# A change to a kernel

A Trainium2 kernel in raw Bass. Each change is traced through the code before it is run; then its result is given, and at the end why.

## The inputs

From the reference program:

~~~python
D_MODEL = 1024
BATCH = 1
SEQ = 1024
DEPTH = 2
DEC_BATCH = 8
DEC_SEQ = 16
PAST_LEN = 256
CHUNK = 64
Q_BLOCK = 128
HEAD_DIM = 64
FOX_HEADS = 4
FOX_DIM = FOX_HEADS * HEAD_DIM
FORGET_BIAS_INIT = 3.0
MLA_HEADS = 8
MLA_NOPE = 64
MLA_ROPE = 32
MLA_V = 64
MLA_Q_RANK = 256
MLA_KV_RANK = 128
MLA_DIM = MLA_HEADS * MLA_V
ROPE_THETA = 10000.0
SWA_HEADS = 4
SWA_KV_HEADS = 2
SWA_DIM = SWA_HEADS * HEAD_DIM
WINDOW = 128
WINDOW_CHUNKS = WINDOW // CHUNK
REL_BUCKETS = 32
REL_MAX_DIST = 128
D_MIX = FOX_DIM + MLA_DIM + SWA_DIM
D_FF = 4 * D_MODEL
SPLIT_SIZES = (FOX_DIM, FOX_DIM, FOX_DIM, FOX_HEADS,
               MLA_Q_RANK, MLA_KV_RANK, MLA_ROPE,
               SWA_DIM, SWA_KV_HEADS * HEAD_DIM, SWA_KV_HEADS * HEAD_DIM)
D_IN = sum(SPLIT_SIZES)
NEG_INF = -1e30
EPS = 1e-6
kernel_name = 'hybrid_fox_mla_swa_stream_step'
_drawn_inputs = setup_inputs
def setup_inputs(seed: int = 0) -> dict:
    key = jax.random.key(seed)
    ks = jax.random.split(key, 23)
    nrm = lambda k, shape, scale=1.0: scale * jax.random.normal(k, shape, jnp.float32)
    swa_len = min(WINDOW, PAST_LEN)
    return {
        'x_prompt': nrm(ks[0], (BATCH, SEQ, D_MODEL)),
        'x_sample': nrm(ks[1], (DEC_BATCH, DEC_SEQ, D_MODEL)),
        'cache_fox_k': nrm(ks[2], (DEPTH, DEC_BATCH, PAST_LEN, FOX_HEADS, HEAD_DIM)),
        'cache_fox_v': nrm(ks[3], (DEPTH, DEC_BATCH, PAST_LEN, FOX_HEADS, HEAD_DIM)),
        'cache_fox_logf': jax.nn.log_sigmoid(FORGET_BIAS_INIT + nrm(ks[4], (DEPTH, DEC_BATCH, PAST_LEN, FOX_HEADS))),
        'cache_mla_ckv': nrm(ks[5], (DEPTH, DEC_BATCH, PAST_LEN, MLA_KV_RANK)),
        'cache_mla_krope': nrm(ks[6], (DEPTH, DEC_BATCH, PAST_LEN, MLA_ROPE)),
        'cache_swa_k': nrm(ks[7], (DEPTH, DEC_BATCH, swa_len, SWA_KV_HEADS, HEAD_DIM)),
        'cache_swa_v': nrm(ks[8], (DEPTH, DEC_BATCH, swa_len, SWA_KV_HEADS, HEAD_DIM)),
        'w_in': nrm(ks[9], (DEPTH, D_MODEL, D_IN), D_MODEL ** -0.5),
        'b_forget': FORGET_BIAS_INIT + nrm(ks[10], (DEPTH, FOX_HEADS), 0.5),
        'g_q_a': 1.0 + nrm(ks[11], (DEPTH, MLA_Q_RANK), 0.05),
        'w_uq': nrm(ks[12], (DEPTH, MLA_Q_RANK, MLA_HEADS * (MLA_NOPE + MLA_ROPE)), MLA_Q_RANK ** -0.5),
        'g_kv_a': 1.0 + nrm(ks[13], (DEPTH, MLA_KV_RANK), 0.05),
        'w_ukv': nrm(ks[14], (DEPTH, MLA_KV_RANK, MLA_HEADS * (MLA_NOPE + MLA_V)), MLA_KV_RANK ** -0.5),
        'swa_sinks': nrm(ks[15], (DEPTH, SWA_HEADS), 0.5),
        'w_out': nrm(ks[16], (DEPTH, D_MIX, D_MODEL), D_MIX ** -0.5),
        'g_attn': 1.0 + nrm(ks[17], (DEPTH, D_MODEL), 0.05),
        'g_mlp': 1.0 + nrm(ks[18], (DEPTH, D_MODEL), 0.05),
        'w_up': nrm(ks[19], (DEPTH, D_MODEL, D_FF), D_MODEL ** -0.5),
        'w_down': nrm(ks[20], (DEPTH, D_FF, D_MODEL), D_FF ** -0.5),
        'rel_bias': nrm(ks[21], (REL_BUCKETS, SWA_HEADS), 0.5),
        'g_final': 1.0 + nrm(ks[22], (D_MODEL,), 0.05),
    }
def setup_inputs(seed=0):
    import zlib
    import numpy as np
    out = dict(_drawn_inputs(seed))
    spreads = {}
    factors = {'g_q_a': 8.0, 'swa_sinks': 38.98}
    for name, (base, spread) in spreads.items():
        noise = np.random.default_rng([zlib.crc32(name.encode()), seed]).standard_normal(out[name].shape)
        drawn = base * np.exp(spread * noise) if base else spread * noise
        out[name] = __import__('jax').numpy.asarray(drawn.astype(out[name].dtype))
    for name, factor in factors.items():
        out[name] = (out[name] * factor).astype(out[name].dtype)
    return out
~~~

## The kernel

This version passes the check below. Parts that the changes do not touch are left out, as marked.

~~~python
from contextlib import ExitStack
import concourse.bass as bass
from concourse import mybir
ALU = mybir.AluOpType
ACT = mybir.ActivationFunctionType
AX_X = mybir.AxisListType.X
F32 = mybir.dt.float32
F32R = mybir.dt.float32r
BF16 = mybir.dt.bfloat16
P = 128
D = 1024
DEPTH = 2
NPT = 8
NT = NPT + 1
TOK = NT * P
KC = D // P
STREAMS, NEW = 8, 16
HD = 64
FOX_H, MLA_H, SWA_H = 4, 8, 4
ROPE, QR, KVR = 32, 256, 128
QK_M = HD + ROPE
QK_X = QK_M + 8
FF = 4 * D
NEG = -1e30
# ... lines 25 to 47 left out
HEADS = {"fox": FOX_H, "swa": SWA_H, "mla": MLA_H}
# ... lines 49 to 51 left out
def key_tiles(kind, t):
    return list(range(max(0, t - 1), t + 1)) if kind == "swa" else list(range(t + 1))
# ... lines 54 to 66 left out
for _t in range(NPT):
    _fox, _swa = tile_units("fox", _t), tile_units("swa", _t)
# ... lines 69 to 84 left out
NATTN, NCHUNK = len(ATTN), _chunks
UNIT_OF = {a: u for u, a in ATTN.items()}
GROUPS = []
for _u in ATTN:
    if UNITS[_u][3] == 1 and UNITS[_u][2] % 2:
        GROUPS[-1].append(_u)
    else:
        GROUPS.append([_u])
GROUP_OF = {_u: g for g, us in enumerate(GROUPS) for _u in us}
TILE_END = [sum(1 for us in GROUPS if UNITS[us[0]][1] <= _t) for _t in range(NPT)]
# ... lines 95 to 102 left out
def group_ending(u):
    return GROUP_OF[u] if u in GROUP_OF and GROUPS[GROUP_OF[u]][-1] == u else None
ITEMS = [("mla", s) for s in range(STREAMS)] + [("swa", p) for p in range(4)] + [("fox", p) for p in range(4)]
KINDS = ("mla", "swa", "fox")
FIRST = {kind: ITEMS.index((kind, 0)) for kind in KINDS}
NI = len(ITEMS)
# ... lines 109 to 115 stand in the diff
    def __init__(self, sem, per_layer, before=0):
        self.sem, self.per_layer, self.before = sem, per_layer, before
    def at(self, layer, k):
        return layer * self.per_layer + (k + self.before)
class Chain:
    def __init__(self, eng, steps, layer):
        self.eng, self.steps, self.layer, self.k = eng, steps, layer, 0
    def link(self, ins):
        self.k += 1
        ins.then_inc(self.steps.sem, 1)
        self.eng.wait_ge(self.steps.sem, self.steps.at(self.layer, self.k))
    def close(self):
        assert self.k == self.steps.per_layer, (self.steps.sem, self.k)
def hybrid_step(nc, a, c, o):
    (y_p, y_s, fk_p, fv_p, lf_p, ckv_p, kr_p, sk_p, sv_p, fk_s, fv_s, lf_s, ckv_s, kr_s, sk_s, sv_s) = o
    with ExitStack() as ctx:
        first = 16512
        def at(name, offset, shape, dt=F32):
            return nc.alloc_sbuf_tensor_at(name, shape, dt, offset=first + offset)
        RING = 0
        RAW = RING + NSLOT * 8192
        HT = RAW + 2 * 4096
        Z = HT + 2 * KC * TOK * 4
# ... lines 139 to 164 left out
        one = keep("one", [P, 1])
# ... lines 166 to 168 left out
        sink_bc = keep("sink_bc", [P, SWA_H])
        nsink = keep("nsink", [P, SWA_H])
# ... lines 171 to 194 left out
        qpeS = at("qpeS", LATT + 4096, [P, STREAMS, MLA_H, NEW])
# ... lines 196 to 231 left out
        kTm = at("kTm", HT, [QK_X, MLA_H, NPT * P])
# ... lines 233 to 242 left out
        qtok = at("qtok", RING + 16384, [P, MLA_H, QK_M])
        ropet = at("ropet", RING + 19456, [P, 2, MLA_H, 16])
        wukv = at("wukv", RING + 20480, [P, MLA_H, 2, HD])
        qTm = [at(f"qTm{i}", RING + 24576 + i * 4096, [QK_X, MLA_H, P]) for i in range(2)]
        omixT = [at(f"omixT{i}", RING + 32768 + i * 4096, [P, KC, P]) for i in range(2)]
        wuq = at("wuq", RING + 40960, [P, 2, MLA_H * QK_M])
# ... lines 249 to 252 left out
        qzs = [at(f"qzs{i}", NRM + 8192 + i * 2048, [P, SWA_H, P]) for i in range(2)]
        fk_c = at("fk_c", HT, [P, STREAMS, 2, 256])
        fv_c = at("fv_c", HT + 16384, [P, STREAMS, 2, 256])
        tabS = at("tabS", HT + 32768, [P, 4, 256])
# ... lines 257 to 260 left out
        lb8 = at("lb8", HT + 41984, [P, 2, FOX_H, NEW])
        lbs = at("lbs", HT + 42496, [P, 2, STREAMS, FOX_H, NEW])
        bias_rows = at("bias_rows", HT + 46592, [P, 144])
        ckv_c = at("ckv_c", HT + 49152, [P, STREAMS, 2, KVR])
        kr_c = at("kr_c", HT + 57344, [P, STREAMS, 2, ROPE])
        sk_c = at("sk_c", HT + 59392, [P, STREAMS, 128])
        sv_c = at("sv_c", HT + 63488, [P, STREAMS, 128])
        lf_c = at("lf_c", HT + 67584, [P, STREAMS, 2, FOX_H])
# ... lines 269 to 273 left out
        wukT = at("wukT", RING + 28672, [HD, MLA_H, P])
        olT = at("olT", RING + 28672, [P, MLA_H, STREAMS, NEW])
        qbdf = at("qbdf", NRM, [P, 2, STREAMS, FOX_H, NEW])
        qlat = at("qlat", NRM + 14976, [P, STREAMS, MLA_H, NEW])
        qbds = at("qbds", LATT + 9216, [P, STREAMS, SWA_H, NEW])
        ps = ctx.enter_context(nc.psum_tensor("ps", [P, 8 * 512], F32))
        def bank(i, n=1):
            return ps[:, i * 512:(i + n) * 512]
        constA = at("constA", Z, [P, P])
        onehot = at("onehot", Z + 1024, [32, 384])
        relb = at("relb", Z + 2560, [32, SWA_H])
        relbb = at("relbb", Z + 2592, [32, SWA_H, P])
        skew = at("skew", Z + 4640, [P, SWA_H, 384])
# ... lines 287 to 291 left out
        skew_h = nc.dram_tensor("bias_skew_scratch", [P, SWA_H, 384], F32)
        def signal(name, per_layer, before=0):
            return Signal(ctx.enter_context(nc.semaphore(name)), per_layer, before)
        const_in = signal("const_in", 0)
        pro = signal("prologue_steps", 0)
        pro_tab = signal("prologue_bias_table", 0)
        pro_pool = signal("prologue_pool", 0)
        skew_out = signal("skew_out", 0)
# ... lines 300 to 319 left out
        kr_ok = signal("kr_rotated", 1)
        lf_neg = signal("forget_neg_abs", 1)
        lf_ln = signal("forget_ln", 1)
        lf_ok = signal("logf_done", 1)
# ... lines 324 to 329 stand in the diff
        kv_mm = signal("kv_product", 24)
        kv_dve = signal("kv_copied_dve", 12)
        kv_act = signal("kv_copied_act", 12)
        sc_mm = signal("scores_ready", len(UNITS))
        sm_done = signal("probs_ready", len(UNITS))
        max_done = signal("max_done", NATTN)
# ... lines 336 to 341 left out
        norm_ok = signal("probs_normalised", NATTN)
        pv_mm = signal("values_product", len(GROUPS))
        o_ev = signal("heads_out_done", len(GROUPS))
        mix_out = [signal(f"mix_out{i}", 16 * NPT // 2) for i in range(2)]
        cache_in = {"mla": signal("cache_mla_in", 16 * (3 + STREAMS)), "swa": signal("cache_swa_in", 16 * 10),
# ... lines 347 to 353 left out
        skt_mm = signal("cache_keys_transposed", NI)
        skt_ev = signal("cache_keysT_copied", NI)
        ssc = signal("stream_scores_ready", NI)
        smax = signal("stream_max_done", NI)
        sexp = signal("stream_probs_ready", NI)
        snorm = signal("stream_probs_normalised", NI)
        spt = signal("stream_probs_transposed", NI)
        spt_ev = signal("stream_probsT_copied", NI)
        spv = signal("stream_values_product", NI)
# ... lines 363 to 398 left out
        dve_chain = signal("dve_chain", DVE_CHAIN)
        pool_chain = signal("pool_chain", POOL_CHAIN)
        toks = [slice(t * P, (t + 1) * P) for t in range(NT)]
# ... lines 402 to 451 left out
        def copy_kv(copy, n):
            if n < 16:
                h, b, rows = kv_keys(n)
                return copy(kTm[0:HD, h, b * 512:(b + 1) * 512], bank(4 + n % 4)[rows, :])
# ... lines 456 to 467 left out
        def _(sp):
            def load(dst, src, sem):
                sp.dma_start(dst, src).then_inc(sem.sem, 16)
            for dst, src in ((relb, a["rel_bias"]), (onehot, c["onehot"]), (identF, c["ident"]), (constA, c["cmask"])):
                load(dst[:], src, const_in)
# ... lines 473 to 476 left out
            for name in ("11", "streams", "12", "22", "S1", "S2"):
                sp.sem_inc(a_out[name].sem, a_out[name].per_layer)
            for l in range(DEPTH):
                def piece(i, src):
                    sp.wait_ge(lo_done.sem, lo_done.at(l, i - 1))
                    w = src.shape[-1] * (src.shape[1] if len(src.shape) == 3 else 1)
                    dst = raw[i % 2][:, 0:w]
                    if len(src.shape) == 3:
                        dst = dst.rearrange("p (k n) -> p k n", k=src.shape[1])
                    load(dst, src, raw_in[i % 2])
                if l > 0:
                    sp.wait_ge(b_lo.sem, b_lo.at(l * NS, 0))
                load(g1_bc[:], a["g_attn"][l].unsqueeze(0).broadcast_to([P, D]), g1_in)
# ... lines 490 to 504 left out
                load(b_bc[:], a["b_forget"][l].unsqueeze(0).broadcast_to([P, FOX_H]), small_in)
                load(sink_bc[:], a["swa_sinks"][l].unsqueeze(0).broadcast_to([P, SWA_H]), small_in)
                for r in range(P // NEW):
                    h = r % SWA_H
                    load(sink_rows[r * NEW:(r + 1) * NEW, :],
                         a["swa_sinks"][l][h:h + 1].unsqueeze(0).broadcast_to([NEW, 1]), small_in)
# ... lines 511 to 513 left out
                load(gq_bc[:], a["g_q_a"][l].unsqueeze(0).broadcast_to([P, QR]), gains_in)
                load(gkv_bc[:], a["g_kv_a"][l].unsqueeze(0).broadcast_to([P, KVR]), gains_in)
# ... lines 516 to 519 left out
                load(kTm[QK_M:QK_X], c["mask_mla_k"].unsqueeze(1).broadcast_to([NPT, MLA_H, NPT * P]), tables_in)
                def query_mask(t):
                    load(qTm[t % 2][QK_M:QK_X], c["mask_mla_q"][t].unsqueeze(1).broadcast_to([NPT, MLA_H, P]), qmask_in)
# ... lines 523 to 525 left out
                sp.wait_ge(skew_out.sem, 16)
                load(bias8[:], bass.AP(skew_h, 127, [[SWA_H * 384 - 1, P], [384, SWA_H], [1, 256]]), tables_in)
# ... lines 528 to 534 left out
                load(kr_p[l, 0].rearrange("(t p) d -> p t d", p=P), zc[:, 0:NPT, 384:416], prep_out)
                load(kr_s[l].rearrange("s q d -> (s q) d"), zc[:, NPT, 384:416], prep_out)
                sp.wait_ge(lat_ok.sem, lat_ok.at(l, NT))
                load(ckv_p[l, 0].rearrange("(t p) d -> p t d", p=P), zc[:, 0:NPT, 256:384], prep_out)
                load(ckv_s[l].rearrange("s q d -> (s q) d"), zc[:, NPT, 256:384], prep_out)
# ... lines 540 to 545 stand in the diff
                    if t + 2 < NPT:
                        sp.wait_ge(qmask_in.sem, qmask_in.at(l, 16 * (t + 2)))
                        query_mask(t + 2)
                sp.wait_ge(max_done.sem, max_done.at(l, NFOX_SWA_END))
                for s in range(STREAMS):
                    load(ckv_c[:, s], a["cache_mla_ckv"][l, s].rearrange("(a p) d -> p a d", p=P), cache_in["mla"])
                load(kr_c[:].rearrange("p s a d -> p (s a) d"),
                     a["cache_mla_krope"][l].rearrange("s (a p) d -> p (s a) d", p=P), cache_in["mla"])
                load(lf_c[:].rearrange("p s a h -> p (s a) h"),
                     a["cache_fox_logf"][l].rearrange("s (a p) h -> p (s a) h", p=P), cache_in["mla"])
                load(winM_f[:], c["mask_window"], cache_in["mla"])
                for dst, src in ((sk_c, "cache_swa_k"), (sv_c, "cache_swa_v")):
                    load(dst[:], a[src][l].rearrange("s p h d -> p s (h d)"), cache_in["swa"])
                sp.wait_ge(sc_mm.sem, sc_mm.at(l, len(UNITS)))
                load(fk_c[:].rearrange("p s a n -> p (s a) n"),
                     a["cache_fox_k"][l].rearrange("s (a p) h d -> p (s a) (h d)", p=P), cache_in["fox"])
                sp.wait_ge(o_ev.sem, o_ev.at(l, len(GROUPS)))
                load(mix_d[NPT - 1], omixT[(NPT - 1) % 2][:].rearrange("p k n -> p (k n)"), mix_out[(NPT - 1) % 2])
                for half in range(2):
                    for h in range(SWA_H):
                        r0 = 64 * half + NEW * h
                        load(bias_rows[r0:r0 + NEW, :],
                             bass.AP(skew_h, h * 384 + 127, [[SWA_H * 384 - 1, NEW], [1, 144]]), cache_in["swa"])
                load(triU[:], c["tri"], cache_in["fox"])
                load(triN[:], c["tri_new"], cache_in["fox"])
                load(maskF_f[:], c["mask_fox_new"], cache_in["fox"])
                load(fv_c[:].rearrange("p s a n -> p (s a) n"),
                     a["cache_fox_v"][l].rearrange("s (a p) h d -> p (s a) (h d)", p=P), cache_in["fox"])
# ... lines 574 to 582 left out
                sp.wait_ge(spv.sem, spv.at(l, NI))
# ... lines 584 to 597 left out
                load(g2_bc[:], a["g_mlp"][l].unsqueeze(0).broadcast_to([P, D]), g2_in)
# ... lines 599 to 618 left out
                def store_hidden(name, s, src):
                    load(a_d[s, A_ROW[name]], src[:], a_out[name])
                def load_hidden(name, s):
                    T = l * NS + s
                    sp.wait_ge(a_out[name].sem, a_out[name].at(T, a_out[name].per_layer))
# ... lines 624 to 640 left out
                def up_turn(s, last):
# ... lines 642 to 664 left out
                    if last:
                        load_hidden("S2", 0)
                        load_hidden("S1", 0)
                        for i in range(2):
                            sp.wait_ge(xm_out[i].sem, xm_out[i].at(l, xm_out[i].per_layer))
# ... lines 670 to 729 left out
            for i in range(2):
                sp.wait_ge(stg_out[i].sem, stg_out[i].at(DEPTH - 1, stg_out[i].per_layer))
        @block.gpsimd
        def _(pool):
# ... lines 734 to 739 left out
            for l in range(DEPTH):
                chain = Chain(pool, pool_chain, l)
                def rsqrt(dst, ms, done):
                    chain.link(nc.gpsimd.tensor_tensor(dst, ms, epsc[:, 0:dst.shape[-1]], ALU.add))
# ... lines 744 to 766 left out
                for t in range(NPT):
                    if t >= 2:
                        pool.wait_ge(nb_mm.sem, nb_mm.at(l, t - 1))
                    nc.gpsimd.tensor_tensor(lb[t % 2][:], logf[:, t, :].unsqueeze(2).broadcast_to([P, FOX_H, P]),
                                            minus8[:].unsqueeze(2).broadcast_to([P, FOX_H, P]),
# ... lines 772 to 776 left out
                def pad_queries(dst, src, planes, t):
                    for r in range(2):
                        rows = slice(64 * r, 64 * r + 64)
                        last = nc.gpsimd.tensor_copy(dst[t % 2][rows, planes(r), :], src[rows, 0:2, toks[t]])
                    last.then_inc(qz_ok.sem, 1)
                def fox_planes(r):
                    return slice(r, FOX_H, 2)
                def swa_planes(r):
                    return slice(2 * r, 2 * r + 2)
# ... lines 786 to 793 left out
                pad_zeros(qzs, swa_planes)
                pad_queries(qzs, qkTs, swa_planes, 0)
                pad_queries(qzs, qkTs, swa_planes, 1)
                for t in range(2, NPT):
                    pool.wait_ge(sc_mm.sem, sc_mm.at(l, scores_behind("fox", t - 2)))
# ... lines 799 to 804 stand in the diff
                    i = u - 4
                    cols = quarter(i)
                    pool.wait_ge(t1_hi.sem, t1_hi.at(l, i + 1))
                    nc.gpsimd.tensor_tensor(hT_lo[:, 1, 0:4, cols], t1f[:], hT_hi[:, 1, 0:4, cols],
                                            ALU.subtract).then_inc(t1_lo.sem, 1)
# ... lines 810 to 880 left out
                chain.close()
# ... lines 882 to 889 left out
        def _(act):
            act.wait_ge(const_in.sem, 16 * 4)
            nc.scalar.copy(identB[:], identF[:])
            nc.scalar.copy(cmaskB[:], constA[:]).then_inc(pro.sem, 1)
            act.wait_ge(pro_pool.sem, 4)
            act.sem_inc(up_ev.sem, UP_EV)
            for l in range(DEPTH):
                chain = Chain(act, act_chain, l)
# ... lines 898 to 902 left out
                def square(t, src, scale, junk, out, done):
                    nc.scalar.activation(junk, src, ACT.Square, scale=scale, accum_out=out).then_inc(done.sem, 1)
# ... lines 905 to 951 left out
                        nc.scalar.copy(ffz[:, t, :], z[:, 256:260]).then_inc(z_ev.sem, 1)
                    else:
                        nc.scalar.copy(zc[:, t, :], z[:, 0:416]).then_inc(z_ev.sem, 1)
                norm1(0)
# ... lines 956 to 971 stand in the diff
                    if t + 2 < NT:
                        norm1(t + 2)
                    if t >= 1:
                        evac_z(t - 1)
# ... lines 976 to 981 left out
                for s in range(1, 4):
# ... lines 983 to 986 left out
                    for t in range(NT):
# ... lines 988 to 999 left out
                        if s == 3 and t == 5:
                            act.wait_ge(lf_neg.sem, lf_neg.at(l, 1))
                            chain.link(nc.scalar.activation(ff_l[:], ff_l[:], ACT.Exp))
                            nc.scalar.activation(ff_l[:], ff_l[:], ACT.Ln, bias=one[:, 0:1]).then_inc(lf_ln.sem, 1)
                for t in range(NT):
# ... lines 1005 to 1012 stand in the diff
                    act.wait_ge(kv_mm.sem, kv_mm.at(l, n + 1))
                    copy_kv(nc.scalar.copy, n).then_inc(kv_act.sem, 1)
                for i in range(len(UNITS) + LAG):
                    if i >= LAG_T and i - LAG_T < len(UNITS) and is_attn(i - LAG_T):
                        for ch, blocks in chunks_of(i - LAG_T):
                            if ch % 2:
                                act.wait_ge(pt_mm.sem, pt_mm.at(l, ch + 1))
                                if ch >= NPTB:
                                    act.wait_ge(pv_mm.sem, pv_mm.at(l, group_of_chunk(ch - NPTB) + 1))
                                w = len(blocks) * P
                                nc.scalar.copy(ptb[ch % NPTB][:, 0:w], bank(5)[:, 0:w]).then_inc(pt_act.sem, 1)
                    if i < len(UNITS):
# ... lines 1025 to 1030 left out
                        elif kind == "q2":
                            act.wait_ge(sc_mm.sem, sc_mm.at(l, i + 1))
                            nc.scalar.mul(qTm[t % 2][0:QK_M], S[0:QK_M, :].rearrange("p (h n) -> p h n", h=MLA_H),
                                          -SCALE_M if t < NPT else 1.0).then_inc(sm_done.sem, 1)
                        else:
# ... lines 1036 to 1038 left out
                            if kind == "swa":
# ... lines 1040 to 1047 left out
                    if i == len(UNITS) + 2:
                        act.wait_ge(wk_mm.sem, wk_mm.at(l, 1))
                        nc.scalar.copy(wukT[:], bank(0, 2)[0:HD, :].rearrange("p (h n) -> p h n", h=MLA_H)
                                       ).then_inc(wk_ev.sem, 1)
                    if i >= LAG and group_ending(i - LAG) is not None:
                        n = group_ending(i - LAG)
                        kind, t, h0, _ = UNITS[GROUPS[n][0]]
                        pairs = sum(UNITS[u][3] for u in GROUPS[n]) // 2
                        act.wait_ge(pv_mm.sem, pv_mm.at(l, n + 1))
                        if t >= 2 and n == TILE_END[t - 1]:
                            act.wait_ge(mix_out[t % 2].sem, mix_out[t % 2].at(l, 16 * (t // 2)))
                        c0 = {"fox": 0, "mla": 2, "swa": 6}[kind] + h0 // 2
# ... lines 1060 to 1067 left out
                act.wait_ge(cache_in["mla"].sem, cache_in["mla"].at(l, cache_in["mla"].per_layer))
                nc.scalar.copy(winM[:], winM_f[:]).then_inc(st_act.sem, 1)
                for i in range(NI + 3):
                    if i == 1:
                        act.wait_ge(st_q.sem, st_q.at(l, 1))
                    if i == FIRST["fox"]:
                        act.wait_ge(cache_in["fox"].sem, cache_in["fox"].at(l, cache_in["fox"].per_layer))
# ... lines 1075 to 1081 left out
                    if i < NI:
# ... lines 1083 to 1088 left out
                        elif ITEMS[i][0] == "swa":
                            nc.scalar.copy(kc[:, 0:256], kt[:, 0:256]).then_inc(skt_ev.sem, 1)
                        else:
                            nc.scalar.copy(kc[:, 0:256], kt[:, 0:256])
                            nc.scalar.copy(kc[0:ROPE, 256:512], kt[0:ROPE, 256:512]).then_inc(skt_ev.sem, 1)
                    if 1 <= i <= NI:
                        n = i - 1
                        kind = ITEMS[n][0]
                        c4 = (slice(None), n % 4, slice(0, 1))
# ... lines 1098 to 1160 left out
                def down_a_high(T, o, freed):
# ... lines 1162 to 1164 left out
                    act.wait_ge(a_in[name].sem, a_in[name].at(T, a_in[name].per_layer))
# ... lines 1166 to 1205 left out
                def up_turn(T, s, first, last):
# ... lines 1207 to 1210 left out
                    if first:
                        for i in range(2):
                            act.wait_ge(xm_out[i].sem, xm_out[i].at(l, xm_out[i].per_layer))
# ... lines 1214 to 1289 left out
        def _(dve):
# ... lines 1291 to 1293 left out
            nc.vector.tensor_copy(relbb[:], relb[:].unsqueeze(2).broadcast_to([32, SWA_H, P])).then_inc(pro_tab.sem, 1)
# ... lines 1295 to 1301 left out
            for l in range(DEPTH):
                chain = Chain(dve, dve_chain, l)
# ... lines 1304 to 1312 left out
                def hT_low(t, src, hi_sem, done):
# ... lines 1314 to 1318 left out
                def stg_copy(m):
                    dve.wait_ge(stg_tp.sem, stg_tp.at(l, m + 1))
                    src = bank(6 + m % 2).rearrange("p (k n) -> p k n", k=4)
                    if m < NT:
                        nc.vector.tensor_copy(qkTf[:, :, toks[m]], src).then_inc(stg_ev.sem, 1)
                    else:
                        nc.vector.tensor_copy(qkTs[:, :, toks[m - NT]], src[:, 0:3, :]).then_inc(stg_ev.sem, 1)
# ... lines 1326 to 1331 left out
                for t in range(NT + 2):
# ... lines 1333 to 1336 left out
                    if t >= 2:
                        if t == 2:
                            dve.wait_ge(skew_out.sem, 16)
# ... lines 1340 to 1346 left out
                dve.wait_ge(small_in.sem, small_in.at(l, small_in.per_layer))
# ... lines 1348 to 1364 left out
                dve.wait_ge(gains_in.sem, gains_in.at(l, gains_in.per_layer))
# ... lines 1366 to 1376 left out
                for t in range(NT):
# ... lines 1378 to 1381 left out
                    if t < NPT:
                        dve.wait_ge(nb_mm.sem, nb_mm.at(l, t + 1))
                        src = bank(2 + t % 2).rearrange("p (h n) -> p h n", h=FOX_H)
                        if t == 0:
                            nc.vector.tensor_copy(nb8[:, :, toks[0]], src).then_inc(nb_ok.sem, 1)
                        else:
                            dve.wait_ge(nb_ok.sem, nb_ok.at(l, t))
                            carry = nb8[:, :, t * P - 1:t * P].broadcast_to([P, FOX_H, P])
                            nc.vector.tensor_tensor(nb8[:, :, toks[t]], src, carry, ALU.add).then_inc(nb_ok.sem, 1)
# ... lines 1391 to 1395 left out
                for i in range(2):
                    dve.wait_ge(stg_out[i].sem, stg_out[i].at(l, stg_out[i].per_layer))
                dve.wait_ge(tables_in.sem, tables_in.at(l, tables_in.per_layer))
                chain.link(nc.vector.tensor_tensor(bias8[:], bias8[:], band[:].unsqueeze(1).broadcast_to([P, SWA_H, 256]),
                                                   ALU.add))
                for i in range(len(UNITS) + LAG):
                    if i >= LAG_T and i - LAG_T < len(UNITS) and is_attn(i - LAG_T):
                        for ch, blocks in chunks_of(i - LAG_T):
                            if ch % 2 == 0:
                                dve.wait_ge(pt_mm.sem, pt_mm.at(l, ch + 1))
                                if ch >= NPTB:
                                    dve.wait_ge(pv_mm.sem, pv_mm.at(l, group_of_chunk(ch - NPTB) + 1))
                                w = len(blocks) * P
                                nc.vector.tensor_copy(ptb[ch % NPTB][:, 0:w], bank(4)[:, 0:w]).then_inc(pt_dve.sem, 1)
                    if LAG_N <= i < len(UNITS) + LAG_N and is_attn(i - LAG_N):
# ... lines 1411 to 1415 left out
                        if kind == "swa":
                            chain.link(nc.vector.tensor_tensor(sums, sums, es[:, n % 4, 0:heads], ALU.add))
                        chain.link(nc.vector.reciprocal(inv, sums))
# ... lines 1419 to 1422 left out
                    if i < len(UNITS):
                        kind, t, h0, heads = UNITS[i]
                        S = bank(2 * (i % 2), 2)
                        if kind == "q1":
                            dve.wait_ge(sm_done.sem, sm_done.at(l, i + 1))
                            q1, q2 = qtok[:, :, HD:HD + 16], qtok[:, :, HD + 16:HD + 32]
                            cos = cs[:, t, 0, :].unsqueeze(1).broadcast_to([P, MLA_H, 16])
                            sin = cs[:, t, 1, :].unsqueeze(1).broadcast_to([P, MLA_H, 16])
                            nc.vector.tensor_tensor(ropet[:, 0], q1, sin, ALU.mult)
                            chain.link(nc.vector.tensor_tensor(ropet[:, 1], q2, sin, ALU.mult))
                            nc.vector.tensor_tensor(q1, q1, cos, ALU.mult)
                            chain.link(nc.vector.tensor_tensor(q2, q2, cos, ALU.mult))
                            nc.vector.tensor_tensor(q1, q1, ropet[:, 1], ALU.subtract)
                            nc.vector.tensor_tensor(q2, q2, ropet[:, 0], ALU.add).then_inc(rope_ok.sem, 1)
                        elif kind != "q2":
# ... lines 1438 to 1446 left out
                            else:
# ... lines 1448 to 1457 left out
                                else:
                                    chain.link(last)
                                    nc.vector.tensor_tensor(es[:, n % 4, 0:heads], nm, nsink[:, h0:h0 + heads],
                                                            ALU.subtract).then_inc(max_done.sem, 1)
                nc.vector.tensor_copy(qpeS[0:ROPE].rearrange("p s h q -> p h s q"),
                                      qTm[0][64:96].rearrange("p h (s q) -> p h s q", s=STREAMS)
                                      ).then_inc(st_q.sem, 1)
                def prepare(i):
                    new = slice(NPT * P, TOK)
# ... lines 1467 to 1474 stand in the diff
                        dve.wait_ge(cache_in["mla"].sem, cache_in["mla"].at(l, cache_in["mla"].per_layer))
                        for e in range(2):
                            nc.vector.tensor_scalar(lb8[:, e], logf[:, NPT, :].unsqueeze(2)
                                                    .broadcast_to([P, FOX_H, NEW]), -8.0, None, ALU.mult)
                            nc.vector.tensor_scalar(lbs[:, e], lf_c[:, :, e, :].unsqueeze(3)
                                                    .broadcast_to([P, STREAMS, FOX_H, NEW]), -8.0, None, ALU.mult)
                    if i in (6, 7):
                        for h in (0, 1) if i == 6 else (2, 3):
                            r, g = h % 2, h // 2
                            rows = slice(64 * r, 64 * r + 64)
                            nc.vector.tensor_copy(qbdf[rows, g, :, h, :],
                                                  qkTf[rows, g, new].rearrange("p (s q) -> p s q", s=STREAMS))
                            rows = slice(64 * g, 64 * g + 64)
                            last = nc.vector.tensor_copy(qbds[rows, :, h, :],
                                                         qkTs[rows, r, new].rearrange("p (s q) -> p s q", s=STREAMS))
# ... lines 1490 to 1492 left out
                nc.vector.tensor_copy(qlat[:].rearrange("p s h q -> p h s q"),
                                      bank(2, 2).rearrange("p (h s q) -> p h s q", h=MLA_H, s=STREAMS)
                                      ).then_inc(ql_ev.sem, 1)
                for i in range(NI + 3):
                    prepare(i)
                    if 2 <= i < NI + 2:
                        n = i - 2
                        kind = ITEMS[n][0]
                        c4 = (slice(None), n % 4, slice(0, 1))
                        w = 256 if kind == "swa" else 384
                        dve.wait_ge(sexp.sem, sexp.at(l, n + 1))
                        if kind == "swa":
                            chain.link(nc.vector.tensor_tensor(den[c4], den[c4], es[c4], ALU.add))
                        chain.link(nc.vector.reciprocal(rinv[c4], den[c4]))
                        nc.vector.tensor_scalar(pbufS[n % 3][:, 0:w], pbufS[n % 3][:, 0:w], rinv[c4], None,
                                                ALU.mult).then_inc(snorm.sem, 1)
                    if 1 <= i <= NI:
                        n = i - 1
                        kind, p = ITEMS[n]
                        c4 = (slice(None), n % 4, slice(0, 1))
                        dve.wait_ge(ssc.sem, ssc.at(l, n + 1))
                        if n >= 3:
# ... lines 1515 to 1528 stand in the diff
                                pbufS[n % 3][:, 0:256], S[:, 0:256], tabS[:, p, :], SCALE64, sink_rows[:, 0:1],
                                ALU.add, ALU.max, mx[c4]))
                        else:
                            chain.link(nc.vector.tensor_reduce(mx[c4], S[:, 0:384], AX_X, ALU.max))
                        nc.vector.tensor_scalar(negm[c4], mx[c4],
                                                {"fox": -SCALE64, "swa": -1.0, "mla": -SCALE_M}[kind], None,
                                                ALU.mult).then_inc(smax.sem, 1)
                    if 2 <= i < NI + 2:
                        n = i - 2
                        w = 256 if ITEMS[n][0] == "swa" else 384
# ... lines 1539 to 1724 left out
        def _(pe):
            pe.wait_ge(pro_tab.sem, 1)
            for h in range(SWA_H):
                last = pe.matmul(bank(4 + h)[:, 0:384], relbb[:, h, :], onehot[:], start=True, stop=True)
            last.then_inc(pro_tab.sem, 1)
            pe.wait_ge(pro.sem, 1)
# ... lines 1731 to 1737 left out
            for l in range(DEPTH):
                def transposes(out, src, h_sem, ready, done, free):
# ... lines 1740 to 1774 left out
                for n in range(4 * NT):
# ... lines 1776 to 1782 left out
                    elif l == 0:
                        pe.wait_ge(pro.sem, 2)
# ... lines 1785 to 1791 left out
                pe.wait_ge(gains_in.sem, gains_in.at(l, gains_in.per_layer))
                pe.wait_ge(kr_ok.sem, kr_ok.at(l, 1))
                for t in range(NT):
                    pe.wait_ge(lat_ok.sem, lat_ok.at(l, t + 1))
                    if t >= 2:
                        pe.wait_ge(kpe_ev.sem, kpe_ev.at(l, t - 1))
# ... lines 1798 to 1809 left out
                pe.wait_ge(tables_in.sem, tables_in.at(l, tables_in.per_layer))
                for n in range(24):
# ... lines 1812 to 1814 left out
                    if n < 16:
                        h, b, rows = kv_keys(n)
                        mm = pe.matmul(bank(4 + n % 4)[rows, :], wukv[:, h, 0, :], latT[:, 2, b * 512:(b + 1) * 512],
                                       start=True, stop=True)
                    else:
                        mm = pe.matmul(bank(4 + n % 4), latT[:, 2, toks[n - 16]], wukv[:, :, 1, :],
                                       start=True, stop=True)
                    mm.then_inc(kv_mm.sem, 1)
                pe.wait_ge(kpe_ev.sem, kpe_ev.at(l, NT))
# ... lines 1824 to 1826 left out
                def scores(u):
# ... lines 1828 to 1833 left out
                    if kind == "q1":
                        for b in range(2):
                            for k in range(2):
                                last = pe.matmul(S[:, b * 512:b * 512 + 384], latT[:, k, toks[t]],
# ... lines 1838 to 1840 left out
                    if kind == "q2":
                        pe.wait_ge(rope_ok.sem, rope_ok.at(l, t + 1))
                        for hh in range(MLA_H):
                            last = pe.transpose(S[0:QK_M, hh * P:(hh + 1) * P], qtok[:, hh, :], identF[:])
                        last.then_inc(sc_mm.sem, 1)
                        return
                    blocks = key_blocks(u)
# ... lines 1848 to 1853 stand in the diff
                    if kind == "swa" and h0 == 0:
                        pe.wait_ge(qz_ok.sem, qz_ok.at(l, t + 3 if t < 2 else 2 * t + 2))
                    for g in range(heads):
                        h, s0 = h0 + g, score_column(kind, t, g)
                        if kind == "fox":
                            q, keys, mask = qzf[t % 2][:, h, :], qkTf[:, 2 + h // 2, :], cmaskB
                        elif kind == "swa":
                            q, keys, mask = qzs[t % 2][:, h, :], qkTs[:, 2, :], None
                        else:
                            q, keys, mask = qTm[t % 2][:, h, :], kTm[:, h, :], None
# ... lines 1864 to 1871 left out
                def wuk_transposes():
                    pe.wait_ge(sm_done.sem, sm_done.at(l, len(UNITS)))
                    for h in range(MLA_H):
# ... lines 1875 to 1877 left out
                def latent_queries():
                    pe.wait_ge(wk_ev.sem, wk_ev.at(l, 1))
                    for h in range(MLA_H):
# ... lines 1881 to 1896 left out
                def values(n):
                    kind, t, h0, _ = UNITS[GROUPS[n][0]]
                    if n >= 2:
                        pe.wait_ge(o_ev.sem, o_ev.at(l, n - 1))
                    heads = [(u, g) for u in GROUPS[n] for g in range(UNITS[u][3])]
                    tiles = key_tiles(kind, t)
                    for ch, _ in chunks_of(GROUPS[n][-1])[-2:]:
                        done = pt_act if ch % 2 else pt_dve
                        pe.wait_ge(done.sem, done.at(l, ch // 2 + 1))
                    for k in range(0, len(heads), 2):
                        for b in tiles:
                            for r in range(2):
# ... lines 1909 to 1911 left out
                                vals = {"fox": Vf, "swa": Vs, "mla": Vm}[kind]
                                vh = h // 2 if kind == "swa" else h
# ... lines 1914 to 1917 left out
                    last.then_inc(pv_mm.sem, 1)
# ... lines 1919 to 1929 left out
                new = slice(NPT * P, TOK)
                def cache_transposes(i):
                    kind, p = ITEMS[i]
                    if p == 0:
                        pe.wait_ge(cache_in[kind].sem, cache_in[kind].at(l, cache_in[kind].per_layer))
# ... lines 1935 to 1953 left out
                def stream_scores(i):
# ... lines 1955 to 1970 left out
                    if kind == "fox":
# ... lines 1972 to 1976 left out
                        for c in range(2):
                            for cached in (True, False):
                                for e in range(2):
                                    s, rows = 2 * p + e, slice(64 * e, 64 * e + 64)
# ... lines 1981 to 1985 left out
                    elif kind == "swa":
                        for cached in (True, False):
                            for e in range(2):
                                rows = slice(64 * e, 64 * e + 64)
# ... lines 1990 to 2258 left out
def kernel(**inputs):
# ... lines 2260 to 2264 left out
    for name in _INS:
        arr = _np.ascontiguousarray(inputs[name])
        arrays[f"in_{name}_dram"] = arr
        ins[name] = nc.dram_tensor(f"in_{name}_dram", arr.shape, mybir.dt.from_np(arr.dtype), kind="ExternalInput").ap()
# ... lines 2269 to 2277 left out
~~~

## The check

Each version is built for the chip and then run in the instruction-level simulator with its race detector on. The run must end, and the outputs must be finite and agree with the reference within bounds. A version can fail by a data race, a semaphore race, a deadlock, NaN or inf, wrong values, a read of memory that it has not written, or a refusal by the build. The simulator fills memory that was never written with NaN and refuses most reads of bytes that still belong to an earlier tile. The race detector takes semaphore waits and drains, with what follows from them, as order. Queue order serves between TensorE's matmuls and transposes, except in the row-tile case below; on another engine it does not order a compute instruction's write after an earlier compute instruction's read, whatever the distance. It also counts as data races, when nothing orders them, two engines on one PSUM bank and 32-partition quadrant, reads included; two matmuls from different row tiles of one tiling mode into one bank and quadrant; and two Pool instructions in which different Q7 cores both read or both write the same 16 partitions, the cores being counted from each operand's start partition. A wait on an engine's compute instruction covers its earlier compute instructions. Most reads of SBUF or PSUM bytes last written under another tensor's name are refused, padding included.

## Change 1, to the kernel above

~~~diff
--- before.py
+++ after.py
@@ -109,7 +109,7 @@
 NFOX_SWA_END = max(n for n, u in UNIT_OF.items() if UNITS[u][0] != "mla") + 1
 NSWA = sum(1 for u in ATTN if UNITS[u][0] == "swa")
 ACT_CHAIN, POOL_CHAIN = 1, 2 * NT + 1
-DVE_CHAIN = 9 + 2 * NT + (NATTN + 2 * NSWA) + (2 * NI + 4)
+DVE_CHAIN = 8 + 2 * NT + (NATTN + 2 * NSWA) + (2 * NI + 4)
 SCALE64 = HD ** -0.5
 SCALE_M = QK_M ** -0.5
 class Signal:
@@ -324,6 +324,8 @@
         lat_tp = signal("lat_transposed", NT)
         lat_ev = signal("lat_copied", NT)
         kpe_ev = signal("kpe_copied", NT)
+        kpe_all = signal("kpe_all_heads_in", 16)
+        tab_ok = signal("stream_bias_table", 3)
         lb_ok = signal("lb_done", NPT)
         nb_mm = signal("nb_product", NPT)
         nb_ok = signal("nb_done", NPT)
@@ -540,6 +542,8 @@
                 sp.wait_ge(lf_ok.sem, lf_ok.at(l, 1))
                 load(lf_p[l, 0].rearrange("(t p) h -> p t h", p=P), logf[:, 0:NPT, :], prep_out)
                 load(lf_s[l].rearrange("s q h -> (s q) h"), logf[:, NPT, :], prep_out)
+                sp.wait_ge(kpe_ev.sem, kpe_ev.at(l, NPT))
+                load(kTm[64:96, 1:MLA_H, :], kTm[64:96, 0:1, :].broadcast_to([ROPE, MLA_H - 1, NPT * P]), kpe_all)
                 for t in range(NPT - 1):
                     sp.wait_ge(o_ev.sem, o_ev.at(l, TILE_END[t]))
                     load(mix_d[t], omixT[t % 2][:].rearrange("p k n -> p (k n)"), mix_out[t % 2])
@@ -799,6 +803,19 @@
                     pad_queries(qzf, qkTf, fox_planes, t)
                     pool.wait_ge(sc_mm.sem, sc_mm.at(l, scores_behind("swa", t - 2)))
                     pad_queries(qzs, qkTs, swa_planes, t)
+                pool.wait_ge(pv_mm.sem, pv_mm.at(l, len(GROUPS)))
+                nc.gpsimd.memset(tabS[:, :, 128:256], NEG).then_inc(tab_ok.sem, 1)
+                pool.wait_ge(tab_ok.sem, tab_ok.at(l, 1))
+                pool.wait_ge(cache_in["swa"].sem, cache_in["swa"].at(l, cache_in["swa"].per_layer))
+                nc.gpsimd.tensor_copy(tabS[:, :, 0:128], bias_rows[:, 0:128].unsqueeze(1).broadcast_to([P, 4, 128])
+                                      ).then_inc(tab_ok.sem, 1)
+                pool.wait_ge(tab_ok.sem, tab_ok.at(l, 2))
+                for s in range(STREAMS):
+                    rows = slice(64 * (s % 2), 64 * (s % 2) + 64)
+                    last = nc.gpsimd.tensor_copy(tabS[rows, s // 2, 128 + NEW * s:128 + NEW * (s + 1)],
+                                                 bias_rows[rows, 128:144])
+                last.then_inc(tab_ok.sem, 1)
+                pool.wait_ge(tab_ok.sem, tab_ok.at(l, 3))
                 for i in range(PC_IN, MLP0):
                     lo(i, i % NSLOT, 1024)
                 def t_rows(u):
@@ -956,16 +973,16 @@
                 norm1(1)
                 in_hi(0)
                 in_hi(1)
-                if l == 0:
-                    act.wait_ge(pro_tab.sem, 2)
-                    nc.scalar.mul(skew[:], bank(4, 4).rearrange("p (h n) -> p h n", h=SWA_H)[:, :, 0:384],
-                                  8.0).then_inc(pro.sem, 1)
-                    act.wait_ge(pro.sem, 2)
-                    act.dma_start(skew_h.ap(), skew[:]).then_inc(skew_out.sem, 16)
                 for t in range(NT):
                     act.wait_ge(tp1.sem, tp1.at(l, t + 1))
                     nc.scalar.copy(h_hi(t), bank(2 * (t % 2), 2).rearrange("p (k n) -> p k n", k=KC)
                                    ).then_inc(hi1.sem, 1)
+                    if t == 0 and l == 0:
+                        act.wait_ge(pro_tab.sem, 2)
+                        nc.scalar.mul(skew[:], bank(4, 4).rearrange("p (h n) -> p h n", h=SWA_H)[:, :, 0:384],
+                                      8.0).then_inc(pro.sem, 1)
+                        act.wait_ge(pro.sem, 2)
+                        act.dma_start(skew_h.ap(), skew[:]).then_inc(skew_out.sem, 16)
                     if t == 0:
                         in_hi(2)
                         in_hi(3)
@@ -1005,8 +1022,7 @@
                     act.wait_ge(lat_ev.sem, lat_ev.at(l, t + 1))
                     src = bank(t % 2)[64:96, 384:512]
                     if t < NPT:
-                        nc.scalar.copy(kTm[64:96, :, toks[t]], src.unsqueeze(1).broadcast_to([ROPE, MLA_H, P])
-                                       ).then_inc(kpe_ev.sem, 1)
+                        nc.scalar.copy(kTm[64:96, 0, toks[t]], src).then_inc(kpe_ev.sem, 1)
                     else:
                         nc.scalar.copy(kpeTs[0:ROPE, :], src).then_inc(kpe_ev.sem, 1)
                 for n in range(1, 24, 2):
@@ -1467,8 +1483,6 @@
                     if i == 2:
                         dve.wait_ge(prep_out.sem, prep_out.at(l, 16 * 10))
                         nc.vector.memset(qbdf[:], 0.0)
-                    if i == 3:
-                        nc.vector.memset(tabS[:], NEG)
                     if i == 4:
                         chain.link(nc.vector.memset(qbds[:], 0.0))
                     if i == 5:
@@ -1515,14 +1529,7 @@
                             dve.wait_ge(spt.sem, spt.at(l, n - 2))
                         S = bank(2 + n % 2)
                         if kind == "swa" and p == 0:
-                            dve.wait_ge(cache_in["swa"].sem, cache_in["swa"].at(l, cache_in["swa"].per_layer))
-                            nc.vector.tensor_copy(tabS[:, :, 0:128],
-                                                  bias_rows[:, 0:128].unsqueeze(1).broadcast_to([P, 4, 128]))
-                            for s in range(STREAMS):
-                                rows = slice(64 * (s % 2), 64 * (s % 2) + 64)
-                                last = nc.vector.tensor_copy(tabS[rows, s // 2, 128 + NEW * s:128 + NEW * (s + 1)],
-                                                             bias_rows[rows, 128:144])
-                            chain.link(last)
+                            dve.wait_ge(tab_ok.sem, tab_ok.at(l, 3))
                         if kind == "swa":
                             dve.sem_inc(has_waited.sem, 1)
                             chain.link(nc.vector.tensor_tensor_reduce(
@@ -1848,6 +1855,8 @@
                     k0, w = blocks[0] * P, len(blocks) * P
                     if kind == "mla" and h0 == 0:
                         pe.wait_ge(qmask_in.sem, qmask_in.at(l, 16 * (t + 1)))
+                        if t == 0:
+                            pe.wait_ge(kpe_all.sem, kpe_all.at(l, 16))
                         pe.wait_ge(sm_done.sem, sm_done.at(l, UNITS.index(("q2", t, 0, 0)) + 1))
                     if kind == "fox" and h0 == 0:
                         pe.wait_ge(qz_ok.sem, qz_ok.at(l, t + 1 if t < 2 else 2 * t + 1))
~~~

### Trace

1. Hunks in order.
- `DVE_CHAIN` goes from 9 to 8 in its constant.
- Semaphores `kpe_all` (16 per layer) and `tab_ok` (3) are added.
- SP waits `kpe_ev` at 8, then a DMA copies `kTm[64:96, 0]` to heads 1..7.
- Pool builds `tabS` after the query padding, from `bias_rows`.
- ACT moves the skew scaling and its DMA behind the first `hi1` copy (banks 4-7, `skew`, `pro`, `skew_out`).
- The ACT kpe copy writes head 0 only.
- DVE loses the `tabS` memset at `i == 3`, its copies, one link and one `cache_in` wait, and gains a wait on `tab_ok` 3.
- PE waits `kpe_all` before mla, t = 0.

2. Chain count. The removed `chain.link(last)` ran once per layer, at n = 8. The memset at `i == 3` carried no link. Nine less one is 8, so `close()` holds.

3. The kTm DMA: shapes and legality. The destination is [32, 7, 1024] fp32. The source is [32, 1, 1024] broadcast to the same shape, with partition as dim 0 on both sides. The destination names each element once and only the source repeats, which the Trainium skill's DMA page allows. Source head 0 and destination heads 1..7 share no bytes. There are few descriptors, with runs of at most 4 KiB. The dtype is equal on both sides, so HWDGE needs no cast.

4. Is the source complete? ACT copies `kTm[64:96, 0, toks[t]]` for t = 0..7, each with one increment. `kpe_ev.at(l, NPT)` is 9l + 8, reached by the copy of t = 7, which covers columns 0..1023. The t = 8 copy goes to `kpeTs`. The SP wait is on engine completions, so the data has landed. The copy's shapes agree: [32, 128] against bank rows 64:96, columns 384:512.

5. Do heads 1..7 collide with another access? `copy_kv` writes `kTm[0:HD]`, partitions 0-63. The mask DMA writes partitions 96-103. The old contents of HT were guarded for ACT's former writes to all heads, and the DMA comes after ACT's last prompt copy, so it inherits every order ACT had. Readers: `scores` for mla reads `kTm[:, h, :]`. At t = 0, h0 = 0, PE waits `kpe_all.at(l, 16)` = 16l + 16, the full increment of the one DMA per layer. Later PE instructions follow that wait. The order of `UNITS` is left out, but `TILE_END` and the `mix_out` waits run with rising t, so t = 0 is the first mla tile. The next overwrite, `fk_c` at HT, follows `sc_mm` at `len(UNITS)`, which lies behind PE's wait.

6. Can SP's new wait close a cycle? SP stands at `kpe_ev` 8 before the mix stores and cache loads. ACT's kpe copies need `lat_ev`, hence PE's latent transposes, which need `gains_in`, `kr_ok` and `lat_ok`. The gain loads are issued earlier on SP. PE's `tables_in` wait comes after those transposes, and its printed loads are earlier too. The query masks for tiles 0 and 1 fall in partly omitted lines before this point, and `query_mask(t + 2)` fits that. Nothing printed upstream of `kpe_ev` needs a later SP instruction.

7. Moved skew. ACT at t = 0 waits `tp1` 1, copies banks 0-1, then waits `pro_tab` 2, which PE meets at its very start. Could PE be stuck on `pro` 2 before producing `tp1` 1? That wait is inside the product loop `for n in range(4 * NT)`. Product 0 needs the transposed tile 0, so `tp1` 1 must precede its use; the exact lines are left out. PE's reuse of banks 4-7 is held by `pro` 2, not by `hi1`, so releasing `hi1` 1 earlier exposes no bank. The transposes stay in banks 0-3.

8. DVE's `skew_out` wait at t == 2. Does ACT need DVE's stage 2 before the skew? ACT needs only tile 0 transposed. The `t >= 2` part looks like `stg_copy(t - 2)`; its lines are left out. ACT then runs `norm1(2)` after issuing the skew DMA, as DVE's stage 2 wants. `stg_copy(0)`, which may overwrite `skew` in Z through `qkTf`, then comes behind DVE's own `skew_out` wait. So the overwrite remains ordered.

9. Pool's first write to `tabS` (HT + 32768..36863). `kTm` takes 8 × 1024 × 4 = 32768 bytes, so it ends exactly where `tabS` begins. What lived there is left out. DVE's old memset sat behind `ssc` waits and a `prep_out` wait; is `pv_mm` at `len(GROUPS)` enough? `bias_rows` at HT + 46592 is loaded only after `o_ev` of all groups, while the caches from HT + 49152 up go in after `max_done`. The stretch between therefore looks like attention values (8 × 512 × 4 = 16384 bytes fits exactly), whose last reader is the last `values`. DVE and ACT work on attention units precedes the probabilities that `values` consumes, so it is covered too. This is inferred from printed offsets and waits, and leaves a small doubt.

10. Pool's sequence. The memset of columns 128:256 gives `tab_ok` 1, which is waited. Then `cache_in["swa"]` is waited at its full 160: two cache tensors plus eight bias loads, 10 × 16. The copy of [128, 4, 128] gives 2, which is waited. Trip s = 0: rows 0:64, plane 0, columns 128:144. s = 3: rows 64:128, plane 1, columns 176:192. s = 7: rows 64:128, plane 3, columns 240:256. The increment makes 3, and it is waited. All 256 columns are written under the name `tabS`, with the same values as before: NEG, bias, diagonal blocks.

11. Q7 cores. A copy starting at partition 64 puts core 0 on 64-79, where the full-width copy had core 4. The Trainium skill's GPSIMD page warns that consecutive Pool instructions are no barrier. The wait on 2 separates the full-width copy from the half-width ones, and the wait on 3 separates them from `lo`. Among the eight small copies any given 16 partitions are always served by the same core. Before the memset, the last padding runs through `qz_ok`, PE's scores and `pv_mm`. All operands are SBUF, so Pool is legal.

12. Does Pool's waiting stall others? `lo(PC_IN..)` is delayed until `cache_in["swa"]`. Could SP wait on `lo_done` before issuing those loads? From the `kpe_all` load through the fox value cache load all SP lines are printed, and none calls `piece`. The loads need `max_done`, `sc_mm` and `o_ev`, none of which depends on a Pool instruction after the padding.

13. Removed DVE link at n = 8. The next `tensor_tensor_reduce` writes `pbufS[2]`, last read by PE's transpose of item 5; `spt` at n - 2 = 6 covers items 0..5. It writes `mx` slot 0, read at n = 4, and the reciprocal links in between cover that read. `tabS` data comes by `tab_ok` 3. Later users of the region follow DVE's reads, and hence Pool's accesses.

14. Weighing. No fault is met in the printed lines. The riskiest new access is Pool's memset of `tabS` over attention storage, closed by `pool.wait_ge(pv_mm.sem, pv_mm.at(l, len(GROUPS)))`; next is PE's read of heads 1..7, closed by the `kpe_all` wait. The remaining doubt is in omitted lines. The forecast is that the version passes.

Verdict before the run: it passes the check (chance of passing: 86 in 100).

### Result

The version passed the check. It also gave the right result on a Trainium2 chip.

## Why change 1 passed

A near version failed with a data race:

~~~text
RaceCondition: Serialization hazard (Pool instruction with Q7 core 4 reading SBUF partitions 64-79 then Pool instruction with Q7 core 0 reading SBUF partitions 64-79): the earlier instruction is Pool instruction #87 and engine Pool is only synchronized with Pool instructions through #86 when the current instruction issues; two Q7 cores both reading, or both writing, the same 16 SBUF partitions at the same time can corrupt data and hang the Pool engine (seen on trn2 hardware). Make the Pool engine wait for the earlier instruction's completion before it issues the current one.
Earlier instruction:
[cut]
~~~

From that version to this one:

~~~diff
--- before.py
+++ after.py
@@ -326,5 +326,5 @@
         kpe_ev = signal("kpe_copied", NT)
         kpe_all = signal("kpe_all_heads_in", 16)
-        tab_ok = signal("stream_bias_table", 2)
+        tab_ok = signal("stream_bias_table", 3)
         lb_ok = signal("lb_done", NPT)
         nb_mm = signal("nb_product", NPT)
@@ -808,5 +808,7 @@
                 pool.wait_ge(tab_ok.sem, tab_ok.at(l, 1))
                 pool.wait_ge(cache_in["swa"].sem, cache_in["swa"].at(l, cache_in["swa"].per_layer))
-                nc.gpsimd.tensor_copy(tabS[:, :, 0:128], bias_rows[:, 0:128].unsqueeze(1).broadcast_to([P, 4, 128]))
+                nc.gpsimd.tensor_copy(tabS[:, :, 0:128], bias_rows[:, 0:128].unsqueeze(1).broadcast_to([P, 4, 128])
+                                      ).then_inc(tab_ok.sem, 1)
+                pool.wait_ge(tab_ok.sem, tab_ok.at(l, 2))
                 for s in range(STREAMS):
                     rows = slice(64 * (s % 2), 64 * (s % 2) + 64)
@@ -814,4 +816,5 @@
                                                  bias_rows[rows, 128:144])
                 last.then_inc(tab_ok.sem, 1)
+                pool.wait_ge(tab_ok.sem, tab_ok.at(l, 3))
                 for i in range(PC_IN, MLP0):
                     lo(i, i % NSLOT, 1024)
@@ -1527,5 +1530,5 @@
                         S = bank(2 + n % 2)
                         if kind == "swa" and p == 0:
-                            dve.wait_ge(tab_ok.sem, tab_ok.at(l, 2))
+                            dve.wait_ge(tab_ok.sem, tab_ok.at(l, 3))
                         if kind == "swa":
                             dve.sem_inc(has_waited.sem, 1)
~~~

The riskiest place is the new Pool build of `tabS`. The full copy reads `bias_rows[:, 0:128]` from partition 0, so Q7 core 4 serves partitions 64-79. For odd `s` the small copies read `bias_rows[rows, 128:144]` with rows 64:128. Cores count from the operand's start partition, so core 0 serves 64-79. The deciding rule is in the message and the stated check: two Pool instructions in which different cores both read, or both write, the same 16 partitions need a completion wait between them.

`.then_inc(tab_ok.sem, 1)` on the full copy and `pool.wait_ge(tab_ok.sem, tab_ok.at(l, 2))` give that wait. The near version lacked both. Its message names core 4 then core 0, both reading 64-79, with Pool synchronized only through #86. Instruction #87 is likely the full copy and the current one likely the first odd-`s` copy. Both also write `tabS` on those partitions, and the same wait covers that.

The third increment moves to `at(l, 3)`, so DVE's wait and the signal's per-layer count rise too. The wait for 3 on Pool likewise keeps the half-width copies away from `lo`; its absence alone was not run.

The trace in hindsight. The forecast was right. Step 11 decided it: core 4 against core 0 on 64-79, separated by the wait on 2, which is exactly the near version's fault. The recounts hold: 10 × 16 = 160, 9l + 8, 9 - 1 = 8, and 128 + 16 × 7 = 240.

Steps 5 (order of `UNITS`), 6, 7, 8, 9 (what lived under `tabS`) and the end of 13 rested partly on left-out lines or inference. The pass settles for the checker that no deadlock, race or stale read arises from the moved skew, the `tabS` overlay or the head-0 broadcast DMA. The chip run gave the right result.

To carry over. When copies move to Pool and a full-width one is followed by one starting at partition 64 over the same rows, count Q7 cores from each operand's start partition, for reads as well as writes, and look for a completion wait between them.
